# A change to a kernel

A Trainium2 kernel in Tile. Each change is traced through the code before it is run; then its result is given, and at the end why.

## The inputs

From the reference program:

~~~python
D_MODEL = 1024
BATCH = 1
SEQ = 2048
DEPTH = 1
HEAD_DIM = 64
N_SLOTS = 8
GROUP_PATTERNS = ((128, 1), (512, 4), (2048, 16))
N_ATTN_GROUPS = len(GROUP_PATTERNS)
ATTN_WIDTH = N_SLOTS * HEAD_DIM
QKV_WIDTH = N_ATTN_GROUPS * ATTN_WIDTH
BLOCK = 128
SSM_WIDTH = 512
SSM_GROUP = 16
SSM_GROUPS = SSM_WIDTH // SSM_GROUP
SSM_STATE = 64
DT_MIN = 1e-3
DT_MAX = 1e-1
N_BRANCHES = 2
D_IN = 3 * QKV_WIDTH + ATTN_WIDTH + 2 * SSM_WIDTH + N_BRANCHES * D_MODEL
DEEPNORM_ALPHA = (2.0 * DEPTH) ** 0.25
DEEPNORM_BETA = (8.0 * DEPTH) ** -0.25
LN_EPS = 1e-5
kernel_name = "hybrid_dilated_attn_s5_gated_deepnorm"
_drawn_inputs = setup_inputs
def setup_inputs(seed: int = 0) -> dict:
    key = jax.random.key(seed)
    ks = jax.random.split(key, 20)
    f32 = jnp.float32
    def nrm(k, shape, scale):
        return jax.random.normal(k, shape, f32) * scale
    x = jax.random.normal(ks[0], (BATCH, SEQ, D_MODEL), f32)
    w_in = nrm(ks[1], (DEPTH, D_MODEL, D_IN), D_MODEL ** -0.5)
    w_in = w_in.at[:, :, 2 * QKV_WIDTH:3 * QKV_WIDTH].multiply(DEEPNORM_BETA)
    lam_re = -0.5 + nrm(ks[2], (DEPTH, SSM_GROUPS, SSM_STATE), 0.01)
    lam_im = (math.pi * jnp.arange(SSM_STATE, dtype=f32))[None, None, :] + nrm(ks[3], (DEPTH, SSM_GROUPS, SSM_STATE), 0.01)
    log_dt = jax.random.uniform(ks[4], (DEPTH, SSM_GROUPS), f32, math.log(DT_MIN), math.log(DT_MAX))
    b_re = nrm(ks[5], (DEPTH, SSM_GROUPS, SSM_STATE, SSM_GROUP), (2.0 * SSM_GROUP) ** -0.5)
    b_im = nrm(ks[6], (DEPTH, SSM_GROUPS, SSM_STATE, SSM_GROUP), (2.0 * SSM_GROUP) ** -0.5)
    c_re = nrm(ks[7], (DEPTH, SSM_GROUPS, SSM_GROUP, SSM_STATE), (2.0 * SSM_STATE) ** -0.5)
    c_im = nrm(ks[8], (DEPTH, SSM_GROUPS, SSM_GROUP, SSM_STATE), (2.0 * SSM_STATE) ** -0.5)
    d_skip = nrm(ks[9], (DEPTH, SSM_WIDTH), 1.0)
    w_glu = nrm(ks[10], (DEPTH, SSM_WIDTH, SSM_WIDTH), SSM_WIDTH ** -0.5)
    b_glu = nrm(ks[11], (DEPTH, SSM_WIDTH), 0.01)
    w_attn_up = nrm(ks[12], (DEPTH, ATTN_WIDTH, D_MODEL), ATTN_WIDTH ** -0.5)
    w_ssm_up = nrm(ks[13], (DEPTH, SSM_WIDTH, D_MODEL), SSM_WIDTH ** -0.5)
    w_o = nrm(ks[14], (DEPTH, D_MODEL, D_MODEL), DEEPNORM_BETA * D_MODEL ** -0.5)
    ln_g = 1.0 + nrm(ks[15], (DEPTH, D_MODEL), 0.01)
    ln_b = nrm(ks[16], (DEPTH, D_MODEL), 0.01)
    return {"x": x, "w_in": w_in, "lam_re": lam_re, "lam_im": lam_im, "log_dt": log_dt,
            "b_re": b_re, "b_im": b_im, "c_re": c_re, "c_im": c_im, "d_skip": d_skip,
            "w_glu": w_glu, "b_glu": b_glu, "w_attn_up": w_attn_up, "w_ssm_up": w_ssm_up,
            "w_o": w_o, "ln_g": ln_g, "ln_b": ln_b}
def setup_inputs(seed=0):
    import zlib
    import numpy as np
    out = dict(_drawn_inputs(seed))
    spreads = {}
    factors = {'lam_re': 64.0,
     'lam_im': 64.0,
     'log_dt': 64.0,
     'b_re': 64.0,
     'b_im': 64.0,
     'c_re': 64.0,
     'c_im': 64.0,
     'w_glu': 3.421,
     'b_glu': 200.0,
     'ln_g': 187.772,
     'ln_b': 187.404}
    for name, (base, spread) in spreads.items():
        noise = np.random.default_rng([zlib.crc32(name.encode()), seed]).standard_normal(out[name].shape)
        drawn = base * np.exp(spread * noise) if base else spread * noise
        out[name] = __import__('jax').numpy.asarray(drawn.astype(out[name].dtype))
    for name, factor in factors.items():
        out[name] = (out[name] * factor).astype(out[name].dtype)
    return out
~~~

## The kernel

This version passes the check below. Parts that the changes do not touch are left out, as marked.

~~~python
import math
from contextlib import ExitStack
import numpy as np
import concourse.bass as bass
import concourse.tile as tile
from concourse import mybir
from concourse._compat import with_exitstack
F32 = mybir.dt.float32
F32R = mybir.dt.float32r
I32 = mybir.dt.int32
AF = mybir.ActivationFunctionType
OP = mybir.AluOpType
PSUM = bass.MemoryType.PSUM
DRAM = bass.MemoryType.DRAM
SEQ, DM = 2048, 1024
HALF = 1024
NPAIR = 4
DIL = (1, 4, 16)
ALPHA = 2.0 ** 0.25
LN_EPS = 1e-5
FAR = 3.0e34
GC = 4
def f32_parts(value, bits, count):
    parts, rest = [], value
    for _ in range(count - 1):
        m, e = math.frexp(rest)
        p = math.ldexp(round(math.ldexp(m, bits)), e - bits)
        parts.append(p)
        rest -= p
    parts.append(rest)
    return parts
@with_exitstack
def layer_kernel(ctx, tc, xT, xnat, w_in, w_au, w_su, w_glu, w_o, bglu, lng, lnb,
                 lam_re, lam_im, log_dt, b_re, b_im, c_re, c_im, dskip, ident_c, tabs_c, out):
    nc = tc.nc
    V, A, P, T, S = nc.vector, nc.scalar, nc.gpsimd, nc.tensor, nc.sync
    consts = ctx.enter_context(tc.tile_pool(name="consts", bufs=1))
    xpool = ctx.enter_context(tc.tile_pool(name="xpool", bufs=1))
    dram = ctx.enter_context(tc.tile_pool(name="dram", bufs=1, space=DRAM))
    psum = ctx.enter_context(tc.tile_pool(name="psum", bufs=1, space=PSUM))
    wp = ctx.enter_context(tc.tile_pool(name="wp", bufs=1))
    ctx.enter_context(tc.manual_schedule())
    ident = consts.tile([128, 128], F32, name="ident")
    S.dma_start(ident, ident_c)
    tabs = consts.tile([128, 2, 256], F32, name="tabs")
    S.dma_start(tabs, tabs_c)
    bgl = consts.tile([128, 4], F32, name="bgl")
    S.dma_start(bgl, bglu)
    def ps_tile(tag, bufs=1):
        return psum.tile([128, 512], F32, name=tag, tag=tag, bufs=bufs)
    uD = dram.tile([512, 16, 128], F32, name="uD")
    yD = dram.tile([512, 16, 128], F32, name="yD")
    attnD = [[dram.tile([128, HALF], F32, name=f"attnD{h}{p}") for p in range(NPAIR)] for h in range(2)]
    zsD = [[dram.tile([128, HALF], F32, name=f"zsD{h}{p}") for p in range(4)] for h in range(2)]
    gsD = [dram.tile([128, HALF], F32, name=f"gsD{d}") for d in range(8)]
    maD = [[dram.tile([128, HALF], F32, name=f"maD{h}{d}") for d in range(8)] for h in range(2)]
    statD = [[dram.tile([3, 2, 2, HALF], F32, name=f"statD{h}{p}") for p in range(NPAIR)] for h in range(2)]
    coefD = [[dram.tile([3, 2, HALF], F32, name=f"coefD{h}{p}") for p in range(NPAIR)] for h in range(2)]
    ncar = (1, 4, 8)
    carD = [[dram.tile([ncar[g], 128, 4, 128], F32, name=f"carD{p}{g}") for g in range(3)]
            for p in range(NPAIR)]
    X = {}
    def load_x(h):
        for kt in range(8):
            raw = wp.tile([128, HALF], F32, name="wraw", tag="wraw", bufs=2)
            S.dma_start(raw, xT[h, kt])
            hi = xpool.tile([128, HALF], F32R, name=f"xh{kt}")
            lo = xpool.tile([128, HALF], F32R, name=f"xl{kt}")
            A.copy(hi, raw)
            V.tensor_tensor(lo, raw, hi.bitcast(F32), op=OP.subtract)
            X["h", kt], X["l", kt] = hi, lo
            yield 1.0
    class Weights:
        def __init__(self, plan):
            self.plan, self.raws, self.splits, self.i = plan, [], [], 0
        def fetch(self, upto):
            while len(self.raws) < min(upto, len(self.plan)):
                src = self.plan[len(self.raws)]
                n = src.shape[1]
                raw = wp.tile([128, HALF], F32, name="wraw", tag="wraw", bufs=2)
                S.dma_start(raw[:, :n], src)
                self.raws.append((raw, n))
        def split(self, upto):
            upto = min(upto, len(self.plan))
            self.fetch(upto)
            while len(self.splits) < upto:
                raw, n = self.raws[len(self.splits)]
                hi = wp.tile([128, HALF], F32R, name="whi", tag="whi", bufs=2)
                lo = wp.tile([128, HALF], F32R, name="wlo", tag="wlo", bufs=2)
                A.copy(hi[:, :n], raw[:, :n])
                P.tensor_tensor(lo[:, :n], raw[:, :n], hi[:, :n].bitcast(F32), op=OP.subtract)
                self.splits.append((hi, lo))
        def take(self):
            self.split(self.i + 1)
            self.i += 1
            return self.splits[self.i - 1]
        def ahead(self):
            self.split(self.i + 1)
            self.fetch(self.i + 2)
    def gemm(wts, nkt, mh, ml, evac, outer=False):
        hi, lo = wts.take()
        last = 3 * nkt - 1
        def mms(ps, t, kt):
            cols = slice(t * 512, (t + 1) * 512)
            wc = slice(kt * 128, (kt + 1) * 128)
            for n, (w, m) in enumerate(((hi, mh), (hi, ml), (lo, mh))):
                T.matmul(ps, w[:, wc], m(kt)[:, cols], start=kt == 0 and n == 0, stop=3 * kt + n == last)
        if outer:
            ps = [ps_tile("proj", 3) for _ in range(2)]
# ... lines 110 to 118 left out
        for t in range(2):
            ps = ps_tile("proj", 3)
            for kt in range(nkt):
                mms(ps, t, kt)
                if kt % 2 == 1:
                    if t == 0 and kt == 1:
                        wts.ahead()
                    if kt < nkt - 1:
                        yield 6 * 0.216
            evac(t, ps)
            yield 6 * 0.216
    def xgemm(wts, evac, outer=False):
        return gemm(wts, 8, lambda k: X["h", k], lambda k: X["l", k], evac, outer)
    def interleave(bulk, bulk_total, side, side_total):
        b = s = 0.0
        bulk_on = side_on = True
        while bulk_on or side_on:
            if side_on and (not bulk_on or s / side_total <= b / bulk_total):
                try:
                    s += next(side)
                except StopIteration:
                    side_on = False
            else:
                try:
                    b += next(bulk)
                except StopIteration:
                    bulk_on = False
    def iter_until(gen, total):
        s = 0.0
        while s < total:
            w = next(gen)
            s += w
            yield w
    def with_load(load, use):
        wts.fetch(wts.i + 1)
        next(load)
        wts.split(wts.i + 1)
        next(load, None)
        for w in use:
            next(load, None)
            yield w
    def chain(gens):
        for g in gens:
            yield from g
    def gdst(ap, g, t):
        if g == 0:
            return ap.rearrange("c (n p) -> c p n", p=16)[:, 8 * t:8 * t + 8, :]
        if g == 1:
            return ap.rearrange("c (a n j) -> c j a n", a=4, j=4)[:, 2 * t:2 * t + 2]
        return ap[:, 512 * t:512 * t + 512]
    def gsrc(ap, g):
        if g == 0:
            return ap.rearrange("c (p n) -> c p n", p=8)
        if g == 1:
            return ap.rearrange("c (j a n) -> c j a n", j=2, a=4)
        return ap
    def gview(ap, g):
        if g == 0:
            return ap.rearrange("c (n p) -> c p n", p=16)
        if g == 1:
            return ap.rearrange("c (a n j) -> c j a n", a=4, j=4)
        return ap
    def pview(ap, g):
        if g == 0:
            return ap.rearrange("c (p n) -> c p n", p=16)
        if g == 1:
            return ap.rearrange("c (j a n) -> c j a n", j=4, a=4)
        return ap
    class Job:
        pass
    def job_proj(ap, wts, h, pair, g):
        j = Job()
        j.h, j.pair, j.g = h, pair, g
        j.QA = ap.tile([128, HALF], F32R, name="QA", bufs=2)
        j.QB = ap.tile([128, HALF], F32R, name="QB", bufs=2)
        j.QL = ap.tile([128, HALF], F32R, name="QL", bufs=2)
        j.KA = ap.tile([128, HALF], F32R, name="KA", bufs=2)
        j.KB = ap.tile([128, HALF], F32R, name="KB", bufs=2)
        j.VT = ap.tile([128, HALF], F32, name="VT", bufs=1)
        def ev_q(t, ps):
            a, b = ps[0:64], ps[64:128]
            A.copy(gdst(j.QA[0:64], g, t), gsrc(a, g))
            A.copy(gdst(j.QB[64:128], g, t), gsrc(b, g))
            V.tensor_tensor(gdst(j.QL[0:64], g, t), gsrc(a, g),
                            gdst(j.QA[0:64].bitcast(F32), g, t), op=OP.subtract)
            V.tensor_tensor(gdst(j.QL[64:128], g, t), gsrc(b, g),
                            gdst(j.QB[64:128].bitcast(F32), g, t), op=OP.subtract)
            A.copy(gdst(j.QA[64:128], g, t), gsrc(a, g))
            A.copy(gdst(j.QB[0:64], g, t), gsrc(b, g))
        def ev_k(t, ps):
            a, b = ps[0:64], ps[64:128]
            A.copy(gdst(j.KA[0:64], g, t), gsrc(a, g))
            A.copy(gdst(j.KB[64:128], g, t), gsrc(b, g))
            V.tensor_tensor(gdst(j.KA[64:128], g, t), gsrc(a, g),
                            gdst(j.KA[0:64].bitcast(F32), g, t), op=OP.subtract)
            V.tensor_tensor(gdst(j.KB[0:64], g, t), gsrc(b, g),
                            gdst(j.KB[64:128].bitcast(F32), g, t), op=OP.subtract)
        def ev_v(t, ps):
            A.copy(gdst(j.VT, g, t), gsrc(ps, g))
        yield from xgemm(wts, ev_q)
        yield from xgemm(wts, ev_k)
        yield from xgemm(wts, ev_v)
        jobs.append(j)
    jobs = []
    og = {}
    zsil = {}
    def fin(ap, h, pair):
        cst = ap.tile([128, 6, 16], F32, name="cst")
        S.dma_start(cst, bass.AP(tensor=statD[h][pair].tensor, offset=statD[h][pair].offset,
                                 ap=[[16, 128], [2 * HALF, 6], [1, 16]]))
        yield
        yield
        nm = cst.rearrange("q (g s) c -> q g s c", g=3)
        M = ap.tile([128, 16], F32, name="cM")
        e = ap.tile([128, 3, 16], F32, name="ce")
        d = ap.tile([128, 3, 16], F32, name="cd")
        V.tensor_tensor(M, nm[:, 0, 0], nm[:, 1, 0], op=OP.min)
        V.tensor_tensor(M, M, nm[:, 2, 0], op=OP.min)
        V.tensor_tensor(e, M[:, None, :].to_broadcast([128, 3, 16]), nm[:, :, 0, :], op=OP.subtract)
        A.activation(e, e, AF.Exp)
        V.tensor_tensor(d, e, nm[:, :, 1, :], op=OP.mult)
        V.tensor_tensor(M, d[:, 0], d[:, 1], op=OP.add)
        V.tensor_tensor(M, M, d[:, 2], op=OP.add)
        V.reciprocal(M, M)
        V.tensor_tensor(e, e, M[:, None, :].to_broadcast([128, 3, 16]), op=OP.mult)
        S.dma_start(bass.AP(tensor=coefD[h][pair].tensor, offset=coefD[h][pair].offset,
                            ap=[[16, 128], [2 * HALF, 3], [1, 16]]), e)
        yield
        yield
        o = [og[pair, g] for g in range(3)]
        for g in range(3):
            cB = ap.tile([128, HALF], F32, name="cB")
            for s in range(2):
                S.dma_start(cB[64 * s:64 * s + 64],
                            bass.AP(tensor=coefD[h][pair].tensor,
                                    offset=coefD[h][pair].offset + (2 * g + s) * HALF,
                                    ap=[[0, 64], [1, HALF]]))
            yield
            yield
            V.tensor_tensor(gview(o[g], g), gview(o[g], g), pview(cB, g), op=OP.mult)
            yield
        for g in (0, 1):
            V.tensor_tensor(pview(o[2], g), pview(o[2], g), gview(o[g], g), op=OP.add)
            yield
        V.scalar_tensor_tensor(o[2], o[2], 0.5, zsil[pair], op0=OP.mult, op1=OP.mult)
        S.dma_start(attnD[h][pair], o[2])
        yield
    fins = []
    def step_fin():
        if fins:
            try:
                next(fins[0])
            except StopIteration:
                fins.pop(0)
    def job_attn(ap, j):
        h, pair, g = j.h, j.pair, j.g
        r = DIL[g]
        bias = ap.tile([128, 2, 256], F32, name="bias", bufs=2)
        for s in range(2):
            slope = 2.0 ** (-(2 * pair + s + 1))
            V.tensor_scalar(bias[:, s], tabs[:, 1 if g == 2 else 0], -8.0 * slope * r, None, op0=OP.mult)
        VA = ap.tile([128, 8, 128], F32R, name="VA", bufs=2)
        VB = ap.tile([128, 8, 128], F32R, name="VB", bufs=2)
        def v_side(q):
            vt = ps_tile("tr")
            for i in range(4):
                T.transpose(vt[:, i * 128:(i + 1) * 128], j.VT[:, (4 * q + i) * 128:(4 * q + i + 1) * 128], ident)
            v4 = vt.rearrange("k (i c) -> k i c", i=4)
            sl = slice(4 * q, 4 * q + 4)
            A.copy(VA[:, sl, 0:64], v4[:, :, 0:64])
            A.copy(VB[:, sl, 64:128], v4[:, :, 64:128])
            V.tensor_tensor(VA[:, sl, 64:128], v4[:, :, 0:64], VA[:, sl, 0:64].bitcast(F32), op=OP.subtract)
            V.tensor_tensor(VB[:, sl, 0:64], v4[:, :, 64:128], VB[:, sl, 64:128].bitcast(F32), op=OP.subtract)
        def save_car():
            keep = {0: slice(7, 8), 1: slice(1, 8, 2), 2: slice(0, 8)}[g]
            cd = carD[pair][g].rearrange("t k f c -> k t f c")
            S.dma_start(cd[:, :, 0], j.KA.bitcast(F32).rearrange("k (t c) -> k t c", c=128)[:, keep])
            S.dma_start(cd[:, :, 1], j.KB.bitcast(F32).rearrange("k (t c) -> k t c", c=128)[:, keep])
            S.dma_start(cd[:, :, 2], VA[:, keep].bitcast(F32))
            S.dma_start(cd[:, :, 3], VB[:, keep].bitcast(F32))
        prev = {}
        car_idx = {}
        for i in range(8):
            if g == 0:
                prev[i] = "tile" if i else ("car" if h else None)
                car_idx[i] = 0
            elif g == 1:
                prev[i] = "tile" if i % 2 else ("car" if h else None)
                car_idx[i] = i // 2
            else:
                prev[i] = "car" if h else None
                car_idx[i] = i
        car = {}
        def load_car(i, what):
            if 0 <= i < 8 and prev[i] == "car":
                n = "kv".index(what)
                car[what, i] = ap.tile([128, 2, 128], F32R, name="car" + what, bufs=2)
                S.dma_start(car[what, i].bitcast(F32), carD[pair][g][car_idx[i]][:, 2 * n:2 * n + 2])
        st = ap.tile([128, 2, 2, 8], F32, name="st", bufs=2)
        PT = {}
        for s in range(2):
            for w in "hl":
                PT[s, w] = ap.tile([128, 4, 128], F32R, name=f"PT{s}{w}")
        Sx, O = {}, {}
        KK = (j.KA, j.KB)
        QQ = (j.QA, j.QB)
        VV = (VA, VB)
        og[pair, g] = ap.tile([128, HALF], F32, name="og", bufs=4)
        def scol(i):
            return (i if g != 1 else (i % 2) * 4 + i // 2)
        def scores(i):
            ps2 = [ps_tile("sca"), ps_tile("scb")]
            qc = slice(i * 128, (i + 1) * 128)
            for s in range(2):
                rows = slice(64 * s, 64 * s + 64)
                def mm(c0, n, k):
                    T.matmul(ps2[s][:, c0:c0 + n], QQ[s][:, qc], k, start=True, stop=False)
                    T.matmul(ps2[s][:, c0:c0 + n], j.QL[rows, qc], k[rows], start=False, stop=True)
                if prev[i] == "tile":
                    mm(0, 256, KK[s][:, (i - 1) * 128:(i + 1) * 128])
                else:
                    if prev[i] == "car":
                        mm(0, 128, car["k", i][:, s])
                    mm(128, 128, KK[s][:, qc])
            lo = 0 if prev[i] else 128
            sx = ap.tile([128, 2, 256], F32, name="Sx", bufs=2)
            Sx[i] = sx
# ... lines 346 to 353 left out
        def transposes(i):
            ps = ps_tile("tr")
            p3 = ps.rearrange("k (s b c) -> k s b c", s=2, b=2)
            even = i % 2 == 0
            for s in range(2):
                for b in range(2):
                    if b == 0 and not prev[i]:
                        continue
                    d = b if not even else 1 - b
                    T.transpose(p3[:, s, d, :], Sx[i][:, s, b * 128:(b + 1) * 128], ident)
            for s in range(2):
                for w in "hl":
                    if prev[i]:
                        src = p3[:, s]
                        dst = PT[s, w][:, 0::3] if even else PT[s, w][:, 1:3]
                        hid = PT[s, "h"][:, 0::3] if even else PT[s, "h"][:, 1:3]
                    else:
                        pos = 0 if even else 2
                        src = p3[:, s, 0 if even else 1]
                        dst = PT[s, w][:, pos]
                        hid = PT[s, "h"][:, pos]
                    if w == "h":
                        A.copy(dst, src)
                    else:
                        V.tensor_tensor(dst, src, hid.bitcast(F32), op=OP.subtract)
        def pv(i):
            if i % 4 == 0:
                O[0], O[1] = ps_tile("oa"), ps_tile("ob")
            units = []
            pc, pp = ((0, 3) if i % 2 == 0 else (2, 1))
            if prev[i] == "car":
                units.append((None, i, pp, 1))
            elif prev[i] == "tile":
                if i % 4 == 0:
                    units.append((i - 1, i, pp, 1))
                else:
                    units.append((i - 1, i - 1, pp - 1, 2))
            nxt = i < 7 and prev[i + 1] == "tile" and i % 4 != 3
            if not nxt:
                units.append((i, i, pc, 1))
            for s in range(2):
                for kt, q, pos, n in units:
                    o = O[s][:, (q % 4) * 128:(q % 4 + n) * 128]
                    w = car["v", i][:, s] if kt is None else VV[s][:, kt]
                    for x in "hl":
                        first = O.get(("n", s, i // 4), True)
                        T.matmul(o, w, PT[s, x][:, pos:pos + n], start=first, stop=False, skip_group_check=True)
                        O["n", s, i // 4] = False
            if i % 4 == 3:
                ot = ap.tile([128, 512], F32, name="ot")
                cols = slice((i - 3) * 128, (i + 1) * 128)
                dst = og[pair, g]
                A.copy(ot[0:64], O[0][64:128])
                A.copy(ot[64:128], O[1][0:64])
                V.tensor_tensor(dst[0:64, cols], O[0][0:64], ot[0:64], op=OP.add)
                V.tensor_tensor(dst[64:128, cols], O[1][64:128], ot[64:128], op=OP.add)
        load_car(0, "k")
        v_side(0)
        yield 0.5
        for step in range(10):
            if step < 8:
                scores(step)
                load_car(step + 1, "k")
            yield 0.45
            if step == 0:
                v_side(1)
                if h == 0:
                    save_car()
            if step >= 2:
                pv(step - 2)
            if 1 <= step <= 8:
                transposes(step - 1)
            load_car(step - 1, "v")
            step_fin()
            yield 1.0
        ps = ps_tile("tr")
        T.transpose(ps[0:32, 0:128], st.rearrange("q a s i -> q (a s i)"), ident)
        sr = ap.tile([32, 128], F32, name="sr")
        dst = statD[h][pair][g]
        if g == 0:
            V.tensor_copy(sr.rearrange("r (p n) -> r p n", p=16),
                          ps[0:32, 0:128].rearrange("r (n p) -> r p n", p=16))
            for a in range(2):
                for s in range(2):
                    S.dma_start(dst[a, s].rearrange("(p b n) -> b p n", p=16, n=8),
                                sr[a * 16 + s * 8:a * 16 + s * 8 + 8].rearrange("b (p n) -> b p n", p=16))
        elif g == 1:
            V.tensor_copy(sr.rearrange("r (j n) -> r j n", j=4),
                          ps[0:32, 0:128].rearrange("r (n j) -> r j n", j=4))
            for a in range(2):
                for s in range(2):
                    for b in range(2):
                        r0 = a * 16 + s * 8 + b * 4
                        S.dma_start(dst[a, s].rearrange("(j f b n) -> b f j n", j=4, f=4, b=2)[b],
                                    sr[r0:r0 + 4].rearrange("f (j n) -> f j n", j=4))
        else:
            V.tensor_copy(sr, ps[0:32, 0:128])
            S.dma_start(dst.rearrange("a s (t q) -> (a s t) q", q=128), sr)
        if g == 2:
            fins.append(fin(ap, h, pair))
        yield 0.2
    def u_block(h, b, outer=False):
        def ev(t, ps):
            ut = wp.tile([128, 512], F32, name="th", tag="th", bufs=2)
            A.copy(ut, ps)
            S.dma_start(uD[b * 128:(b + 1) * 128, 8 * t:8 * t + 8, 64 * h:64 * h + 64],
                        ut.rearrange("c (p n) -> c p n", p=8))
        return xgemm(wts, ev, outer)
    def za_block(ap, pair):
        def ev(t, ps):
            if t == 0:
                zsil[pair] = ap.tile([128, HALF], F32, name="zs", bufs=1)
            zt = wp.tile([128, 512], F32, name="th", tag="th", bufs=2)
            A.activation(zt, ps, AF.Tanh, scale=0.5)
            V.scalar_tensor_tensor(zsil[pair][:, t * 512:(t + 1) * 512], zt, 1.0, ps, op0=OP.add, op1=OP.mult)
        return xgemm(wts, ev)
    def zs_block(h, b, outer=False):
        def ev(t, ps):
            zt = wp.tile([128, 512], F32, name="th", tag="th", bufs=2)
            A.activation(zt, ps, AF.Tanh, scale=0.5)
            V.scalar_tensor_tensor(zt, zt, 1.0, ps, op0=OP.add, op1=OP.mult)
            S.dma_start(zsD[h][b][:, t * 512:(t + 1) * 512], zt)
        return xgemm(wts, ev, outer)
    def gate_block(d):
        def ev(t, ps):
            zt = wp.tile([128, 512], F32, name="th", tag="th", bufs=2)
            A.activation(zt, ps, AF.Tanh, scale=0.5)
            S.dma_start(gsD[d][:, t * 512:(t + 1) * 512], zt)
        return xgemm(wts, ev)
    KEPT = 2
    plan = []
    for h in range(2):
        plan += [w_in[40 + b] for b in range(4)]
        for pair in range(NPAIR):
            for g in range(3):
                plan += [w_in[12 * m + g * 4 + pair] for m in range(3)]
                if g == 2:
                    plan.append(w_in[36 + pair])
        plan += [w_in[44 + b] for b in range(4)]
    for h in (1, 0):
# ... lines 494 to 498 left out
        for d in range(8):
            if h == 0 or d < KEPT:
                plan.append(w_in[56 + d])
            plan.append(w_su[d])
        for grp in range(2):
            for q in range(4):
                plan += [w_o[q, 0], w_o[q, 1]]
    wts = Weights(plan)
    def drain(g):
        for _ in g:
            pass
    BLK = 48 * 0.216
    with tc.tile_pool(name="ap", bufs=1) as ap:
        pend = None
        for h in range(2):
            bulk = [with_load(load_x(h), u_block(h, 0, outer=True))] + [u_block(h, b) for b in range(1, 4)]
            n = 4
            for pair in range(NPAIR):
                for g in range(3):
                    bulk.append(job_proj(ap, wts, h, pair, g))
                    n += 3
                    if g == 2:
                        bulk.append(za_block(ap, pair))
                        n += 1
                    if pend is None:
                        drain(chain(bulk))
                    else:
                        interleave(chain(bulk), n * BLK, pend, 16.0)
                    pend = job_attn(ap, jobs.pop())
                    bulk, n = [], 0
            if h == 0:
                part = iter_until(pend, 5.0)
                interleave(chain([zs_block(0, b, outer=b == 3) for b in range(4)]), 4 * BLK, part, 5.0)
        def tail():
            yield from pend
            while fins:
                step_fin()
                yield 1.0
        interleave(chain([zs_block(1, b) for b in range(4)]), 4 * BLK, tail(), 26.0)
    gp = ctx.enter_context(tc.tile_pool(name="gp", bufs=1))
    def load_act(src, i):
        raw = gp.tile([128, HALF], F32, name="ld", tag="ld", bufs=2)
        S.dma_start(raw, src)
        hi = gp.tile([128, HALF], F32R, name=f"ah{i}", tag=f"a{2 * i}")
        lo = gp.tile([128, HALF], F32R, name=f"al{i}", tag=f"a{2 * i + 1}")
        A.copy(hi, raw)
        V.tensor_tensor(lo, raw, hi.bitcast(F32), op=OP.subtract)
        return hi, lo
    def stage_a(h):
        act = []
        for d in range(8):
            th = {}
            def ev_g(t, ps):
                th[t] = wp.tile([128, 512], F32, name="th", tag="th", bufs=2)
                A.activation(th[t], ps, AF.Tanh, scale=0.5)
            def ev_y(t, ps):
                V.scalar_tensor_tensor(th[t], th[t], 1.0, ps, op0=OP.add, op1=OP.mult)
                S.dma_start(maD[h][d][:, t * 512:(t + 1) * 512], th[t])
            yield from xgemm(wts, ev_g)
            if d == 0:
                for p in range(NPAIR):
                    act.append(load_act(attnD[h][p], p))
            yield from gemm(wts, 4, lambda k: act[k][0], lambda k: act[k][1], ev_y)
    def s5(sp):
        G = 32
        prm = {}
        for nm, src in (("lr", lam_re), ("li", lam_im), ("ld", log_dt), ("dk", dskip)):
            prm[nm] = sp.tile([128, G], F32, name="p_" + nm)
            S.dma_start(prm[nm], src)
        cnt = [0]
        def small(n=1):
            cnt[0] += 1
            return sp.tile([128, n * G], F32, name=f"sm{cnt[0]}")
        tmp = {}
        def tm(k):
            if k not in tmp:
                tmp[k] = small()
            return tmp[k]
        def mul(o, a, b):
            V.tensor_tensor(o, a, b, op=OP.mult)
        def add(o, a, b):
            V.tensor_tensor(o, a, b, op=OP.add)
        def sub(o, a, b):
            V.tensor_tensor(o, a, b, op=OP.subtract)
        def ts(o, a, s1, op0, s2=None, op1=None):
            if s2 is None:
                V.tensor_scalar(o, a, s1, None, op0=op0)
            else:
                V.tensor_scalar(o, a, s1, s2, op0=op0, op1=op1)
        def rnd(o, a):
            ts(o, a, 12582912.0, OP.add)
            ts(o, o, 12582912.0, OP.subtract)
        def poly(o, r, cs):
            ts(o, r, cs[0], OP.mult, cs[1], OP.add)
            for c in cs[2:]:
                mul(o, o, r)
                ts(o, o, c, OP.add)
        ib = sp.tile([128, G], I32, name="ib")
        def pow2(o, k):
            ts(o, k, 127.0, OP.add, 8388608.0, OP.mult)
            V.tensor_copy(ib, o)
            V.tensor_copy(o, ib.bitcast(F32))
# ... lines 601 to 673 left out
        pr = sp.tile([128, G, 9], F32, name="pwr")
        pi = sp.tile([128, G, 9], F32, name="pwi")
# ... lines 676 to 679 left out
        tp = sp.tile([128, G, 4], F32, name="tpw")
        def cmul(dr, di, a_r, a_i, b_r, b_i, tt):
            mul(dr, a_r, b_r)
            mul(tt, a_i, b_i)
            sub(dr, dr, tt)
            mul(di, a_r, b_i)
            mul(tt, a_i, b_r)
            add(di, di, tt)
# ... lines 688 to 692 left out
        Q1 = sp.tile([128, G, 8], F32, name="Q1")
        Q2 = sp.tile([128, G, 8], F32, name="Q2")
        w3 = sp.tile([128, 3, G, 8], F32, name="w3", tag="E2")
# ... lines 696 to 704 left out
        P1 = sp.tile([128, G, 9], F32, name="P1")
        P2 = sp.tile([128, G, 9], F32, name="P2")
# ... lines 707 to 710 left out
        ks = sp.tile([128, 16, 8, 3], F32, name="ks")
        for par in range(2):
            rows = slice(64 * par, 64 * par + 64)
            ev = lambda ap_: ap_[rows].rearrange("s (a b) k -> s a b k", b=2)[:, :, par, 8]
            V.tensor_copy(ks[rows, :, 0, 0], ev(pr))
            V.tensor_copy(ks[rows, :, 0, 1], ev(pi))
        tk = sp.tile([128, 16], F32, name="tk")
# ... lines 718 to 722 left out
        K0D = dram.tile([16, G, 240], F32, name="K0D")
        zt = sp.tile([16, 112], F32, name="zt0")
# ... lines 725 to 727 left out
        for nm in ("r0", "i0", "r1", "i1"):
            zb[nm] = sp.tile([128, 192], F32, name="zb" + nm)
            V.memset(zb[nm][:, 0:64], 0.0)
        def setup(c):
            g0 = c * GC
            gs = slice(g0, g0 + GC)
            E = sp.tile([128, GC, 8, 16], F32, name="E")
            E2 = sp.tile([128, GC, 9, 16], F32, name="E2", tag="E2")
            F = sp.tile([128, GC, 9, 16], F32, name="F", bufs=2)
            for nm, src in (("br", b_re), ("bi", b_im), ("cr", c_re), ("ci", c_im)):
                prm[nm] = sp.tile([128, GC, 16], F32, name="p_" + nm, bufs=2)
                S.dma_start(prm[nm], src[:, gs])
            yield 0
            bj = lambda ap_, n: ap_[:, gs, :, None].to_broadcast([128, GC, n, 16])
# ... lines 742 to 750 left out
            MI = sp.tile([128, GC, 128], F32, name="MI", bufs=2)
            MD = sp.tile([128, GC, 128], F32, name="MD", bufs=2)
            for q in range(GC // 4):
                ps = ps_tile("sca")
                for i in range(4):
                    gg = 4 * q + i
                    T.matmul(ps[0:16, i * 128:(i + 1) * 128], E[:, gg, 7, :],
                             F[:, gg, 0:8, :].rearrange("s k c -> s (k c)"), start=True, stop=True)
                k0 = sp.tile([16, 4, 128], F32, name="k0")
                A.copy(k0, ps[0:16].rearrange("c (g m) -> c g m", g=4))
                S.dma_start(K0D[:, g0 + 4 * q:g0 + 4 * q + 4, 112:240], k0)
                yield 1.0
                pt = ps_tile("tr")
                for i in range(4):
                    gg = 4 * q + i
                    T.transpose(pt[:, i * 128:(i + 1) * 128], E[:, gg].rearrange("s j c -> s (j c)"), ident)
                A.copy(MI[:, 4 * q:4 * q + 4], pt.rearrange("c (g m) -> c g m", g=4))
                yield 0.5
            for i in range(8):
# ... lines 770 to 777 left out
        def load_u(pg):
            if pg >= 16:
                return
            uT[pg] = sp.tile([128, 2, 2, 128], F32, name="uT", bufs=4)
            for i in range(2):
                ch = (2 * pg + i) * 16
                for hh in range(2):
                    S.dma_start(uT[pg][:, i, hh],
                                uD[ch:ch + 16, 8 * hh:8 * hh + 8].rearrange("c j n -> j c n"))
        mats = {}
        def setup_all():
            for c in range(G // GC):
                while c >= front[0] + 2:
                    yield None
                mats[c] = yield from setup(c)
        front = [0]
        st_gen = setup_all()
        def ensure(c):
            while c < G // GC and c not in mats:
                w = next(st_gen, None)
                yield w or 0.0
        def feed():
            w = next(st_gen, None)
            return w or 0.0
        BRI, XSt = {}, {}
        def part_a(pg):
            F, MI, MD = mats[2 * pg // GC]
            U = uT[pg]
            ps = ps_tile("sca")
            for i in range(2):
                T.matmul(ps[:, i * 256:(i + 1) * 256], MI[:, (2 * pg + i) % GC],
                         U[:, i].rearrange("s h n -> s (h n)"), start=True, stop=True)
            BR = sp.tile([128, 2, 128], F32, name="BR", bufs=2)
            BI = sp.tile([128, 2, 128], F32, name="BI", bufs=2)
            for i in range(2):
                rows = slice(64 * i, 64 * i + 64)
                src = ps[:, i * 256:(i + 1) * 256].rearrange("s (h n) -> s h n", h=2)
                A.copy(BR[rows], src[0:64])
                A.copy(BI[rows], src[64:128])
            BRI[pg] = (BR, BI)
        def part_b(pg):
            BR, BI = BRI[pg]
            sc = lambda n, w: ks[:, pg, n, w:w + 1]
            D = slice(64, 192)
            def stt(o, a, s, b):
                V.scalar_tensor_tensor(o, a, s, b, op0=OP.mult, op1=OP.add)
# ... lines 824 to 830 left out
            for n in range(7):
                d = 1 << n
                r, i_ = zb[f"r{cur}"], zb[f"i{cur}"]
                r2_, i2_ = zb[f"r{1 - cur}"], zb[f"i{1 - cur}"]
                Dd = slice(64 - d, 192 - d)
                stt(r2_[:, D], r[:, Dd], sc(n + 1, 0), r[:, D])
                stt(i2_[:, D], i_[:, Dd], sc(n + 1, 0), i_[:, D])
# ... lines 838 to 841 left out
            r, i_ = zb[f"r{cur}"], zb[f"i{cur}"]
            D1 = slice(63, 191)
            XS = sp.tile([128, 2, 2, 128], F32, name="XS", bufs=2)
            for i in range(2):
                rows = slice(64 * i, 64 * i + 64)
                A.copy(XS[0:64, i, 0], r[rows, D1])
                A.copy(XS[64:128, i, 0], i_[rows, D1])
            stt(BR[:, 0], r[:, D1], sc(0, 0), BR[:, 0])
            stt(BI[:, 0], i_[:, D1], sc(0, 0), BI[:, 0])
            for i in range(2):
                rows = slice(64 * i, 64 * i + 64)
                scr = lambda w: ks[rows, pg, 0, w:w + 1]
                V.scalar_tensor_tensor(XS[0:64, i, 1], i_[rows, D1], scr(2), BR[rows, 0], op0=OP.mult, op1=OP.add)
# ... lines 855 to 857 left out
        def part_c(pg):
            F, MI, MD = mats[2 * pg // GC]
            U, XS = uT[pg], XSt[pg]
            Y = sp.tile([128, 2, 2, 128], F32, name="Y", bufs=1)
            py = ps_tile("scb")
            for i in range(2):
                gg = (2 * pg + i) % GC
                o = py[:, i * 256:(i + 1) * 256]
                T.matmul(o, MD[:, gg], U[:, i].rearrange("s h n -> s (h n)"), start=True, stop=False)
                T.matmul(o, F[:, gg, 1:9, :].rearrange("s k c -> s (k c)"),
                         XS[:, i].rearrange("s h n -> s (h n)"), start=False, stop=True)
# ... lines 869 to 874 left out
        NP_ = G // 2
# ... lines 876 to 898 left out
    Y_ = {}
    def yprep(h, mp):
        for b in range(4):
            y = gp.tile([128, HALF], F32, name="ld", tag="ld", bufs=2)
            S.dma_start(y, yD[b * 128:(b + 1) * 128, :, 64 * h:64 * h + 64])
            yield 0.5
            t = mp.tile([128, HALF], F32, name="yt", tag="m15")
# ... lines 906 to 911 left out
            yf = mp.tile([128, HALF], F32, name=f"yf{b}", tag=f"m{8 + b}")
            V.scalar_tensor_tensor(yf, t, 1.0, y, op0=OP.add, op1=OP.mult)
            hi = mp.tile([128, HALF], F32R, name=f"yh{b}", tag=f"m{b}")
            lo = mp.tile([128, HALF], F32R, name=f"yl{b}", tag=f"m{4 + b}")
# ... lines 916 to 920 left out
    def stage_glu(h, sact):
        for e in range(4):
            box = {}
            def ev(t, ps):
                if t == 0:
                    box["zs"] = gp.tile([128, HALF], F32, name="ld", tag="ld", bufs=2)
                    S.dma_start(box["zs"], zsD[h][e])
                    box["hi"] = gp.tile([128, HALF], F32R, name=f"sh{e}", tag=f"a{2 * e}")
                    box["lo"] = gp.tile([128, HALF], F32R, name=f"sl{e}", tag=f"a{2 * e + 1}")
                cols = slice(t * 512, (t + 1) * 512)
                th = wp.tile([128, 512], F32, name="th", tag="th", bufs=2)
                A.activation(th, ps, AF.Tanh, scale=0.5, bias=bgl_h[:, e:e + 1])
                V.scalar_tensor_tensor(th, th, 1.0, Y_[e][2][:, cols], op0=OP.add, op1=OP.mult)
                V.tensor_tensor(th, th, box["zs"][:, cols], op=OP.mult)
                A.activation(box["hi"][:, cols], th, AF.Copy, scale=0.125)
                V.scalar_tensor_tensor(box["lo"][:, cols], th, 0.125, box["hi"][:, cols].bitcast(F32),
                                       op0=OP.mult, op1=OP.subtract)
                if t == 1:
                    sact.append((box["hi"], box["lo"]))
            yield from gemm(wts, 4, lambda k: Y_[k][0], lambda k: Y_[k][1], ev)
    bgl_h = consts.tile([128, 4], F32, name="bgl_h")
    V.tensor_scalar(bgl_h, bgl, 0.5, None, op0=OP.mult)
    def stage_b(h, mp, sact, mact):
        for d in range(8):
            box = {}
            hi = mp.tile([128, HALF], F32R, name=f"mh{d}", tag=f"m{d}")
            lo = mp.tile([128, HALF], F32R, name=f"ml{d}", tag=f"m{8 + d}")
            kept = h == 0 or d < KEPT
            def ma():
                box["ma"] = gp.tile([128, HALF], F32, name="ld", tag="ld", bufs=2)
                S.dma_start(box["ma"], maD[h][d])
            def ev_g(t, ps):
                box[t] = wp.tile([128, 512], F32, name="th", tag="th", bufs=2)
                A.activation(box[t], ps, AF.Tanh, scale=0.5)
                if t == 0:
                    ma()
            def ev_y(t, ps):
                cols = slice(t * 512, (t + 1) * 512)
                th = box[t]
                V.scalar_tensor_tensor(th, th, 1.0, ps, op0=OP.add, op1=OP.mult)
                V.tensor_tensor(th, th, box["ma"][:, cols], op=OP.add)
                A.activation(hi[:, cols], th, AF.Copy, scale=0.5)
                V.scalar_tensor_tensor(lo[:, cols], th, 0.5, hi[:, cols].bitcast(F32),
                                       op0=OP.mult, op1=OP.subtract)
            if kept:
                yield from xgemm(wts, ev_g)
            else:
                for t in range(2):
                    box[t] = wp.tile([128, 512], F32, name="th", tag="th", bufs=2)
# ... lines 970 to 973 left out
    def token_rows(ap_, h, tt):
        return ap_.rearrange("(n p) d -> p n d", p=16)[2 * tt:2 * tt + 2, 64 * h:64 * h + 64]
    def stage_c(h, mact):
        banks = ("proj", "proj", "proj", "scb")
        for grp in range(2):
            tts = range(4 * grp, 4 * grp + 4)
            H = {tt: gp.tile([128, DM], F32, name=f"h{tt}", tag=f"a{tt}") for tt in tts}
# ... lines 981 to 1007 left out
    def layer_norm(h, tt, x):
        bs = wp.tile([128, 2, 6], F32, name="bs", tag="bs", bufs=2)
        mv = wp.tile([128, 2], F32, name="mv", tag="mv", bufs=2)
# ... lines 1011 to 1013 left out
        v = wp.tile([128, 4], F32, name="rv", tag="rv", bufs=2)
        ri = wp.tile([128, 1], I32, name="ri", tag="ri", bufs=2)
# ... lines 1016 to 1033 left out
    LN = {}
    def gates_ahead():
        for d in range(KEPT, 8):
            yield from gate_block(d)
    box = {}
    def s5_side():
        with tc.tile_pool(name="sp", bufs=1) as sp:
            yield from s5(sp)
        box["mp"] = ctx.enter_context(tc.tile_pool(name="mp", bufs=1))
        yield from yprep(1, box["mp"])
    interleave(chain([stage_a(1), gates_ahead()]), 14.5 * BLK, s5_side(), 300.0)
    mp = box["mp"]
    for nm, src, tags in (("g", lng, ("sca", "tr")), ("b", lnb, ("oa", "ob"))):
        LN[nm] = []
        for q in range(2):
            stg = wp.tile([128, 512], F32, name="th", tag="th", bufs=2)
# ... lines 1050 to 1063 left out
_OUTS = [((SEQ, DM), 'float32')]
def host_layout(inp):
# ... lines 1066 to 1071 left out
    def blocks(w, nf):
        kk, ff = w.shape
        return c(w.reshape(kk // 128, 128, ff // nf, nf).transpose(2, 1, 0, 3).reshape(ff // nf, 128, -1))
# ... lines 1075 to 1092 left out
    d["dskip"] = c(np.tile(a["d_skip"][0].reshape(32, 16).T, (8, 1)))
# ... lines 1094 to 1103 left out
def kernel(**inputs):
# ... lines 1105 to 1108 left out
    for name, a in host_layout(inputs).items():
        arrays[f"in_{name}_dram"] = a
        args[name] = nc.dram_tensor(f"in_{name}_dram", a.shape, mybir.dt.from_np(a.dtype), kind="ExternalInput").ap()
    args["out"] = nc.dram_tensor("out_0_dram", (SEQ, DM), F32, kind="ExternalOutput").ap()
# ... lines 1113 to 1117 left out
~~~

## The check

Each version is built for the chip and then run in the instruction-level simulator with its race detector on. The run must end, and the outputs must be finite and agree with the reference within bounds. A version can fail by a data race, a semaphore race, a deadlock, NaN or inf, wrong values, a read of memory that it has not written, or a refusal by the build. The simulator fills memory that was never written with NaN and refuses most reads of bytes that still belong to an earlier tile. Tile gives a tile its slot at its first write; tiles of one tag take their slots in the order in which the code first writes them, while other ready work may be reordered; a deadlock over slots is found when the kernel is built. The race detector takes semaphore waits and drains, with what follows from them, as order. Queue order serves between TensorE's matmuls and transposes, except in the row-tile case below; on another engine it does not order a compute instruction's write after an earlier compute instruction's read, whatever the distance. It also counts as data races, when nothing orders them, two engines on one PSUM bank and 32-partition quadrant, reads included; two matmuls from different row tiles of one tiling mode into one bank and quadrant; and two Pool instructions in which different Q7 cores both read or both write the same 16 partitions, the cores being counted from each operand's start partition. A wait on an engine's compute instruction covers its earlier compute instructions. Most reads of SBUF or PSUM bytes last written under another tensor's name are refused, padding included.

## Change 1, to the kernel above

~~~diff
--- before.py
+++ after.py
@@ -199,12 +199,12 @@
             a, b = ps[0:64], ps[64:128]
             A.copy(gdst(j.QA[0:64], g, t), gsrc(a, g))
             A.copy(gdst(j.QB[64:128], g, t), gsrc(b, g))
+            A.copy(gdst(j.QA[64:128], g, t), gsrc(a, g))
+            A.copy(gdst(j.QB[0:64], g, t), gsrc(b, g))
             V.tensor_tensor(gdst(j.QL[0:64], g, t), gsrc(a, g),
                             gdst(j.QA[0:64].bitcast(F32), g, t), op=OP.subtract)
             V.tensor_tensor(gdst(j.QL[64:128], g, t), gsrc(b, g),
                             gdst(j.QB[64:128].bitcast(F32), g, t), op=OP.subtract)
-            A.copy(gdst(j.QA[64:128], g, t), gsrc(a, g))
-            A.copy(gdst(j.QB[0:64], g, t), gsrc(b, g))
         def ev_k(t, ps):
             a, b = ps[0:64], ps[64:128]
             A.copy(gdst(j.KA[0:64], g, t), gsrc(a, g))
@@ -316,9 +316,8 @@
                 S.dma_start(car[what, i].bitcast(F32), carD[pair][g][car_idx[i]][:, 2 * n:2 * n + 2])
         st = ap.tile([128, 2, 2, 8], F32, name="st", bufs=2)
         PT = {}
-        for s in range(2):
-            for w in "hl":
-                PT[s, w] = ap.tile([128, 4, 128], F32R, name=f"PT{s}{w}")
+        for w in "hl":
+            PT[w] = ap.tile([128, 2, 4, 128], F32R, name="PT" + w)
         Sx, O = {}, {}
         KK = (j.KA, j.KB)
         QQ = (j.QA, j.QB)
@@ -361,21 +360,14 @@
                         continue
                     d = b if not even else 1 - b
                     T.transpose(p3[:, s, d, :], Sx[i][:, s, b * 128:(b + 1) * 128], ident)
-            for s in range(2):
-                for w in "hl":
-                    if prev[i]:
-                        src = p3[:, s]
-                        dst = PT[s, w][:, 0::3] if even else PT[s, w][:, 1:3]
-                        hid = PT[s, "h"][:, 0::3] if even else PT[s, "h"][:, 1:3]
-                    else:
-                        pos = 0 if even else 2
-                        src = p3[:, s, 0 if even else 1]
-                        dst = PT[s, w][:, pos]
-                        hid = PT[s, "h"][:, pos]
-                    if w == "h":
-                        A.copy(dst, src)
-                    else:
-                        V.tensor_tensor(dst, src, hid.bitcast(F32), op=OP.subtract)
+            if prev[i]:
+                src = p3
+                sel = slice(0, 4, 3) if even else slice(1, 3)
+            else:
+                src = p3[:, :, 0 if even else 1]
+                sel = 0 if even else 2
+            A.copy(PT["h"][:, :, sel], src)
+            V.tensor_tensor(PT["l"][:, :, sel], src, PT["h"][:, :, sel].bitcast(F32), op=OP.subtract)
         def pv(i):
             if i % 4 == 0:
                 O[0], O[1] = ps_tile("oa"), ps_tile("ob")
@@ -397,7 +389,7 @@
                     w = car["v", i][:, s] if kt is None else VV[s][:, kt]
                     for x in "hl":
                         first = O.get(("n", s, i // 4), True)
-                        T.matmul(o, w, PT[s, x][:, pos:pos + n], start=first, stop=False, skip_group_check=True)
+                        T.matmul(o, w, PT[x][:, s, pos:pos + n], start=first, stop=False, skip_group_check=True)
                         O["n", s, i // 4] = False
             if i % 4 == 3:
                 ot = ap.tile([128, 512], F32, name="ot")
@@ -417,8 +409,8 @@
             yield 0.45
             if step == 0:
                 v_side(1)
-                if h == 0:
-                    save_car()
+            if step == 1 and h == 0:
+                save_car()
             if step >= 2:
                 pv(step - 2)
             if 1 <= step <= 8:
@@ -429,29 +421,32 @@
         ps = ps_tile("tr")
         T.transpose(ps[0:32, 0:128], st.rearrange("q a s i -> q (a s i)"), ident)
         sr = ap.tile([32, 128], F32, name="sr")
-        dst = statD[h][pair][g]
         if g == 0:
             V.tensor_copy(sr.rearrange("r (p n) -> r p n", p=16),
                           ps[0:32, 0:128].rearrange("r (n p) -> r p n", p=16))
-            for a in range(2):
-                for s in range(2):
-                    S.dma_start(dst[a, s].rearrange("(p b n) -> b p n", p=16, n=8),
-                                sr[a * 16 + s * 8:a * 16 + s * 8 + 8].rearrange("b (p n) -> b p n", p=16))
         elif g == 1:
             V.tensor_copy(sr.rearrange("r (j n) -> r j n", j=4),
                           ps[0:32, 0:128].rearrange("r (n j) -> r j n", j=4))
-            for a in range(2):
-                for s in range(2):
+        else:
+            V.tensor_copy(sr, ps[0:32, 0:128])
+        fins.append(save_stats(statD[h][pair][g], sr, g))
+        if g == 2:
+            fins.append(fin(ap, h, pair))
+        yield 0.2
+    def save_stats(dst, sr, g):
+        yield
+        for a in range(2):
+            for s in range(2):
+                if g == 0:
+                    S.dma_start(dst[a, s].rearrange("(p b n) -> b p n", p=16, n=8),
+                                sr[a * 16 + s * 8:a * 16 + s * 8 + 8].rearrange("b (p n) -> b p n", p=16))
+                elif g == 1:
                     for b in range(2):
                         r0 = a * 16 + s * 8 + b * 4
                         S.dma_start(dst[a, s].rearrange("(j f b n) -> b f j n", j=4, f=4, b=2)[b],
                                     sr[r0:r0 + 4].rearrange("f (j n) -> f j n", j=4))
-        else:
-            V.tensor_copy(sr, ps[0:32, 0:128])
+        if g == 2:
             S.dma_start(dst.rearrange("a s (t q) -> (a s t) q", q=128), sr)
-        if g == 2:
-            fins.append(fin(ap, h, pair))
-        yield 0.2
     def u_block(h, b, outer=False):
         def ev(t, ps):
             ut = wp.tile([128, 512], F32, name="th", tag="th", bufs=2)
~~~

### Trace

1. Hunks in order.
 - `ev_q`: the two ACT copies into `QA[64:128]` and `QB[0:64]` move ahead of the two Vector subtracts; one `proj` bank is read.
 - `PT`: four tiles `[128, 4, 128]` become two, `PTh` and `PTl`, of `[128, 2, 4, 128]` in pool `ap`, one slot each.
 - `transposes`: four ACT/Vector pairs become one `A.copy` and one `V.tensor_tensor`, with `sel` indexing; bank `tr`.
 - `pv`: the moving operand becomes `PT[x][:, s, pos:pos + n]`.
 - `save_car` moves from step 0 to step 1; it reads KA, KB, VA, VB.
 - The statistics DMAs move into a generator `save_stats`, appended to `fins`; `sr` (tag `sr`, one slot) is read there.

2. `ev_q`. Does a subtract read bytes not yet written, or meet another engine on its bank? QL[0:64] reads QA[0:64], written by the first copy; QL[64:128] reads QB[64:128], written by the second. The moved copies write other partitions, QA[64:128] and QB[0:64]. ACT and Vector both read the `proj` bank, and Tile serializes same-bank pairs from two engines. The scores matmuls come later. Closed.

3. `PT` space and shape. Before: 4 tiles of 4·128·4 = 2048 bytes per partition, 8192 in all. After: 2 of 4096, again 8192. No growth.
 For even i with `prev[i]`, `sel = slice(0, 4, 3)` selects 0 and 3, so the destination is [128, 2, 2, 128], matching `p3`. For odd i it selects 1 and 2. Without `prev`, `p3[:, :, 0]` or `p3[:, :, 1]` is [128, 2, 128], matching an integer `sel`. Each operand has at most three free dimensions, Vector takes only one tensor from PSUM, and 4-byte dtypes are used throughout.

4. `PT` values.
 - i=0, h=0, g=0: only b=1 is transposed, to d=1-1=0; src is d=0 and position 0, and `pc`=0 for even.
 - i=3: b=0 goes to d=0 and position 1 (`pp`), b=1 to d=1 and position 2 (`pc`).
 - i=4: b=1 goes to d=0 and position 0; b=0 to d=1 and position 3 (`pp`).
 - i=7: as i=3.
 The two-position unit `(i-1, i-1, pp-1, 2)` reads 2,3 for even i and 0,1 for odd i. At step 5, `pv(3)` precedes `transposes(4)`, so positions 0 and 1 still hold tiles 2 and 3. Each position read was written, and `PTl` reads `PTh` after the ACT copy. Closed.

5. `save_car` at step 1. Both `v_side` calls precede it, so VA and VB are full. KA, KB, VA and VB have two slots, and the next job takes the other one. Only h=1 reads `carD`. Closed.

6. `save_stats` itself. Nested after `job_attn`, but called only when the generator runs, so the name exists. For g=0 and g=1 it issues the former DMAs; for g=2 the last line issues one. Addresses are unchanged. In `fins` it stands before `fin` of the same pair, so `cst` is read after the statistics are written. The data path is right.

7. The number of calls. `step_fin` does one `next(fins[0])` per step, ten per job. A `save_stats` needs two: the first reaches its `yield`, the second issues the DMAs and raises StopIteration, which pops it without advancing the next entry. `fin` counts thus:
 - next 1 loads `cst`; next 3 computes coefficients and stores them;
 - nexts 5, 8, 11 load `cB`; nexts 7, 10, 13 multiply `o[0]`, `o[1]`, `o[2]`;
 - next 14 adds `o[0]` into `o[2]`; next 15 adds `o[1]`;
 - next 16 does the final multiply and store; next 17 ends.

8. Pair 0 of h=0. The g=0 job has an empty `fins`, then appends its statistics. The g=1 job spends calls 1 and 2 on them; the g=2 job likewise with those of g=1. When the g=2 job ends, `fins` is [save_stats of g=2, fin of pair 0].
 Pair 1, g=0 job: calls 1 and 2 go to save_stats, calls 3 to 10 to `fin` nexts 1 to 8. At its end save_stats(pair 1, g=0) is appended behind the unfinished `fin`.
 Pair 1, g=1 job: step k makes call 11+k, which is `fin` next 9+k. Next 14 therefore falls at step 5.

9. Does the delay reach a slot? `og[pair, g] = ap.tile([128, HALF], F32, name="og", bufs=4)`. Slots go to (0,0), (0,1), (0,2), (1,0); the fifth tile, (1,1), needs the slot of (0,0). Its first write is at `if i % 4 == 3` in `pv(3)`: `V.tensor_tensor(dst[0:64, cols], O[0][0:64], ot[0:64], op=OP.add)`, and `pv(step - 2)` gives i=3 at step 5. The last read of `og` (0,0) is the add in next 14, `V.tensor_tensor(pview(o[2], g), pview(o[2], g), gview(o[g], g), op=OP.add)` with g=0.
 Within step 5 the code runs `pv(step - 2)` first and `step_fin()` after `transposes` and `load_car`. So the first write of the fifth `og` comes before the last read of the first, and both are on Vector.
 Before the change: the g=0 job did nexts 1 to 10, the g=1 job's step k did next 11+k, so next 14 fell at step 3, two steps before the write. The two calls that the new g=2 `save_stats` takes consume that margin exactly.

10. Consequence. The write waits for the release of the (0,0) slot, the release waits for the add, and under `tc.manual_schedule()` the add stands behind the write in the Vector order. In that written order the add cannot overtake it. This is a cycle over slots, which the build finds.

11. `sr`, the same way. In pair 1's g=1 job nexts 9 to 17 use calls 11 to 19, and call 20 (step 9) only brings save_stats(pair 1, g=0) to its `yield`. After the loop, `V.tensor_copy(sr.rearrange("r (j n) -> r j n", j=4), ...)` first writes the new `sr`, with one slot, while the DMAs that read the old `sr` are coded in the next job's step 0. That is the same order of first write before last read, met later.

12. `zsil`, one slot. Its reader, next 16, moves to step 7 of the g=1 job, about 0.5 + 7·1.45 + 0.45 = 11.1 of 16, or 0.69. The next writer is `za_block`'s first evacuation, at 3.5 of 4 blocks, or 0.875. The read still comes first. Closed.

13. Weighing. The query, `PT`, transpose and carry edits hold. The deferred statistics push `fin` back by two calls, and with `og` on four slots the first write of `og` (1,1) precedes the last read of `og` (0,0) on the same engine; `sr` then likely fails in the same way. The `og` cycle is met first and depends on code order, not on timing. The remaining doubt is whether the builder could lift the add ahead of the write, which manual scheduling makes unlikely. The forecast is a slot deadlock found at the build.

Verdict before the run: it deadlocks (chance of passing: 4 in 100).

### Result

The version deadlocked.

~~~text
DeadlockException: Deadlock detected!
Tile og_2420 (needed by I-2710, InstTensorTensor from kernel.py::400) is waiting for a slot of tag 'og' (without tag= or offset=, a tile's tag is its name) of pool 'ap' (bufs=4); all of that tag's slots are held by og_1081, og_1561, og_1974, og_658.
Tile tr_2750 (needed by I-2751, InstMatmult from kernel.py::362) is waiting for a slot of tag 'tr' (without tag= or offset=, a tile's tag is its name) of pool 'psum' (bufs=1); all of that tag's slots are held by tr_2712.
If the tiles on a line above must be live at the same time, raise bufs= for their tag or give some of them another tag.
  line 1108, in kernel: with tile.TileContext(nc) as tc:
~~~

## Trying a fix

Steps 9 and 10: og_2420 is `og` (1,1), stuck at kernel.py::400 behind the four held slots; tr_2750 waits for tr_2712 in the wake of that. Each `save_stats` must stop spending two `fin` calls, yet stay before its pair's `cst` load; step 11's `sr` needs the same.

~~~diff
--- before.py
+++ after.py
@@ -265,5 +265,8 @@
         yield
     fins = []
+    late_stats = []
     def step_fin():
+        while late_stats:
+            save_stats(*late_stats.pop(0))
         if fins:
             try:
@@ -430,10 +433,9 @@
         else:
             V.tensor_copy(sr, ps[0:32, 0:128])
-        fins.append(save_stats(statD[h][pair][g], sr, g))
+        late_stats.append((statD[h][pair][g], sr, g))
         if g == 2:
             fins.append(fin(ap, h, pair))
         yield 0.2
     def save_stats(dst, sr, g):
-        yield
         for a in range(2):
             for s in range(2):
~~~

The statistics leave at step 0 of the next job, before any `fin` call, so `fin` next 14 returns to step 3 of the g=1 job, ahead of the `og` write at step 5. The single `sr` slot is read long before its next write. The `cst` load directly follows the g=2 store, a dependency that Tile orders. In `tail`, the last `fin` keeps `fins` non-empty, so the last statistics are stored. The remaining risk is a fault in the merged `PT` operands. Chance of passing: 88 in 100.

The patched version passed the check.

The run confirms that the slot deadlock is gone and that the patched version passes; it was not run on a chip. The patch cures the fault: `late_stats` takes no `fin` call. The stores stay deferred to the next job's step 0. What is given up is that the g=2 statistics store and the `cst` load stand in separate steps: they now share one. The `PT`, query and carry hunks passed together and were not tested alone. The same patch restores the order for `sr`.

## Why change 1 failed

The rule comes from the message and the code: `og` has `bufs=4`, so a fifth tile is first written only after one of the four is released, and under the manual schedule that release must not depend on work coded behind the write on the same engine. In the original no `save_stats` stood in front of `fin`, which left two steps between the last read and the write.

On a chip. The build stops while the instructions are being ordered, so no program exists and nothing reaches a chip.

The trace in hindsight. The forecast was right. Steps 7 to 9 decided it: fourteenth `next`, call 16, step 5, with the fifth `og` first written earlier in that step. One count is false: step 1 speaks of four ACT/Vector pairs in `transposes`, but the old loop over two `s` and two `w` issued two `A.copy` and two `V.tensor_tensor`, which are two pairs; nothing later rests on that count. The message settles step 13's doubt whether the builder could lift the add; that part leaned on builder behaviour.

Step 11's order for `sr` recounts correctly, but that it ends in the same way, as step 13 says, was not run: the old `sr` is read by sync DMAs, which are not behind the Vector copy in its own queue. The patched version lacks that order, since `step_fin` issues all waiting statistics DMAs at step 0 of the next job, before the next `sr` write.

To carry over. When a generator is put ahead of others in a list that is advanced one entry per step, recount at which step each delayed last read falls, and compare it with the first write of the tile that needs that slot, down to the order within the step.
